# A change to a kernel

A Trainium2 kernel in raw Bass. Each change is traced through the code before it is run; then its result is given, and at the end why.

## The inputs

From the reference program:

~~~python
D_MODEL = 2048
BATCH = 1
SEQ = 256
DEPTH = 2
HEAD_DIM = 64
EPS = 1e-6
NEG = -1e30
A_WIDTH = D_MODEL // 2
A_BLOCKS = 16
A_BLOCK = A_WIDTH // A_BLOCKS
CONV_WIDTH = 4
RG_C = 8.0
B_HEADS = (D_MODEL // 2) // HEAD_DIM
B_WIDTH = B_HEADS * HEAD_DIM
DILATION_PAIRS = ((128, 1), (512, 4), (2048, 16))
EVEN_IN = 2 * A_WIDTH + 3 * B_WIDTH
EVEN_MIX = A_WIDTH + B_WIDTH
C_HEADS = D_MODEL // (2 * HEAD_DIM)
C_QK = HEAD_DIM
C_V = 2 * HEAD_DIM
ODD_IN = C_HEADS * (4 * C_QK + C_V)
ODD_MIX = C_HEADS * C_V
Q_BLOCK = 128
ROPE_THETA = 500000.0
ROT_DIM = HEAD_DIM // 4
D_FF = -(-8 * D_MODEL // (3 * 256)) * 256
N_EVEN = (DEPTH + 1) // 2
N_ODD = DEPTH // 2
kernel_name = "hybrid_rglru_dilated_diffattn_encoder"
~~~

The reference program's inputs, by name, type and shape:

~~~text
x: float32 [1, 256, 2048]
norm_mix_pre: float32 [2, 2048]
norm_mix_post: float32 [2, 2048]
norm_ffn_pre: float32 [2, 2048]
norm_ffn_post: float32 [2, 2048]
ev_w_in: float32 [1, 2048, 5120]
ev_conv_w: float32 [1, 4, 1024]
ev_conv_b: float32 [1, 1024]
ev_w_r: float32 [1, 2, 16, 64, 64]
ev_b_r: float32 [1, 2, 1024]
ev_w_i: float32 [1, 2, 16, 64, 64]
ev_b_i: float32 [1, 2, 1024]
ev_lam: float32 [1, 2, 1024]
ev_w_out: float32 [1, 2048, 2048]
od_w_in: float32 [1, 2048, 6144]
od_lam_q1: float32 [1, 64]
od_lam_k1: float32 [1, 64]
od_lam_q2: float32 [1, 64]
od_lam_k2: float32 [1, 64]
od_subln: float32 [1, 128]
od_w_out: float32 [1, 2048, 2048]
ffn_w_gate: float32 [2, 2048, 5632]
ffn_w_up: float32 [2, 2048, 5632]
ffn_w_down: float32 [2, 5632, 2048]
~~~

## The kernel

This version passes the check below. Parts that the changes do not touch are left out, as marked.

~~~python
import math
from contextlib import ExitStack
import numpy as np
import concourse.bass as bass
from concourse import mybir
F32 = mybir.dt.float32
F32R = mybir.dt.float32r
BF16 = mybir.dt.bfloat16
ALU = mybir.AluOpType
ACT = mybir.ActivationFunctionType
AX = mybir.AxisListType
P = 128
T = 256
NT = T // P
D = 2048
KC = 512
KT = KC // P
NC = D // KC
# ... lines 19 to 23 left out
AW = D // 2
AT = AW // P
CONV = 4
DFF = -(-8 * D // (3 * 256)) * 256
NF = DFF // KC
CV = 2 * HD
LAM_INIT = 0.8 - 0.6 * math.exp(-0.3)
SCRATCH = 1024
RAW, HI, LO = 3, 4, 3
# ... lines 33 to 38 stand in the diff
PAR = 3 * 2 * AT + (CONV + 1) * AT
C_LAM, C_BR, C_BI, C_CW, C_CB = 0, 2 * AT, 4 * AT, 6 * AT, 6 * AT + CONV * AT
HEADS_OF_GROUP = 8
SERIES = 9
class Task:
    def __init__(self, kind, b=0, layer=None, slot=None, passes=(0, 3), src=None, what=None, g=0, t=0, c=0, i=0,
                 n=0, u=0, s=0, head=0, head_free=0, v_group=0, evac=None):
        self.kind, self.b, self.layer = kind, b, layer
        self.slot, self.passes = slot, passes
        self.src, self.what = src, what
        self.g, self.t, self.c, self.i = g, t, c, i
        self.n, self.u, self.s = n, u, s
        self.head, self.head_free, self.v_group, self.evac = head, head_free, v_group, evac
        self.rope = 0
        self.hi = self.e = self.m = self.stat = self.sq = self.update = self.gained = None
        self.prev_pt = self.tok_free = self.stage_free = None
class Slot:
    def __init__(self, u, kg, n, first, last, w, cb=0, region="h", layer=0):
        self.u, self.n, self.first, self.last, self.layer = u, n, first, last, layer
        self.w, self.kg, self.cb, self.lhs = w, kg, cb, (region, kg)
        self.recurrent = w == "ev_out" and kg < 2
        self.adds, self.starts = w in ("ev_out", "od_out", "down"), w != "down" and kg == 0
        self.pre, self.early, self.mid, self.post = [], [], [], []
# ... lines 62 to 67 left out
        self.layer, self.tasks, self.peeled, self.loop, self.tail = layer, tasks, peeled, loop, tail
def ahead(u, lead):
    return u + 1 + min(lead, 1 + max(u, 0) // 2)
# ... lines 71 to 77 left out
        self.stat, self.update, self.squared, self.y_gained = {}, {}, {}, {}
# ... lines 79 to 81 left out
def mixer_slots(plan, layer):
    slots, evacs, b = [], {}, 2 * layer
    def unit(w, kg, cb, region, first, last):
        slots.append(plan.slot(w, kg, plan.n, first, last, cb=cb, region=region, layer=layer))
# ... lines 86 to 93 left out
    def put(slot, front=False, **what):
        task = Task(layer=layer, b=b, **what)
# ... lines 96 to 98 left out
        for kg in range(NC):
# ... lines 100 to 107 left out
    for kg in range(NC):
# ... lines 109 to 116 left out
        for kind, lag in (("s0", 0), ("pt", 1), ("pv", 2), ("s", 0)):
# ... lines 118 to 123 left out
    for g, start in enumerate(starts):
        kg = g + 2 if layer == 0 else g
# ... lines 126 to 129 left out
        for t in range(NT):
            s = n_in if kg == 2 else start + HEADS_OF_GROUP + 2
            task = Task("T", b, layer, src="tok", g=kg, t=t, head=last_head)
            slots[s].post.insert(t if kg == 2 else len(slots[s].post), task)
    plan.heads += HEADS_OF_GROUP * groups
    if layer == 0:
        slot_of = [(12, 17, 21, 25)[i // 2] + 2 * (i % 2) for i in range(AT)]
        for i, s in enumerate(slot_of):
# ... lines 138 to 142 left out
            put(s + 3 - i % 2, kind="rg_scan", i=i)
            if i + 2 < AT:
# ... lines 145 to 152 stand in the diff
        for i in range(4):
            put(PAR_SLOT + i, kind="par", i=i)
    for i, s in enumerate(KEYS_SLOT[layer]):
        put(s, kind="zero_keys", i=i)
    put(len(slots) - 12, kind="gains")
    slots[-12].post[-1].b = b + 1
    return slots
def half(slot, t, after_high=(), after_low=()):
    if not after_high and not after_low:
        return [Task("half", slot=slot, t=t)]
    high, low, rest = (Task("half", slot=slot, t=t, passes=(j, j + 1)) for j in range(3))
    return [high, *after_high, low, *after_low, rest]
def hi(u):
    return Task("hi", u=u)
def lo(u):
    return Task("lo", u=u)
def add_output(slot, t):
    return [Task("add_output", slot=slot, t=t)] if slot.adds else []
def run(slots):
# ... lines 172 to 198 stand in the diff
def boundary(b, before, after):
    update, turn, square = boundary_tasks(b)
# ... lines 201 to 204 left out
    tasks = [hi(u + 3)] + half(s0, 0) + [lo(u + 2)] + half(s1, 0) + half(s0, 1, [add(s1, 0), add(s0, 0)])
    tasks += [hi(u + 4), y_square(s1, 0)] + half(s2, 0, [lo(u + 3)]) + [add(s2, 0), y_square(s0, 0), add(s0, 1)]
    tasks += half(s1, 1) + half(s3, 0)
    tasks += [add(s1, 1), lo(u + 4), y_square(s2, 0), y_gain(1, 0), y_square(s0, 1), add(s3, 0), y_square(s1, 1), y_gain(0, 0), y_gain(1, 1, "dve"), y_gain(0, 1, "dve")]
    tasks += half(s2, 1, [y_square(s3, 0)]) + [rms_y(0), add(s2, 1), update(0, 0), hi(u + 5), y_square(s2, 1)]
    tasks += half(s3, 1)
    tasks += [update(1, 0), lo(u + 5), add(s3, 1), turn(0, 0), y_square(s3, 1), y_gain(2, 1), y_gain(2, 0), rms_y(1), turn(1, 0)]
    tasks += half(e, 0)
# ... lines 213 to 220 left out
def last_boundary(b, before):
    update, turn, square = boundary_tasks(b)
# ... lines 223 to 225 left out
    tasks = half(s0, 0) + [hi(u + 3), lo(u + 2)] + half(s1, 0) + [add(s0, 0), y_square(s0, 0), y_gain(0, 0)]
# ... lines 227 to 236 left out
def number(plan, tasks):
    for task in tasks:
# ... lines 239 to 257 left out
        elif task.kind in ("rms_x", "rms_y"):
# ... lines 259 to 261 left out
        elif task.kind in ("square", "y_square"):
# ... lines 263 to 272 left out
        if task.kind in ("evac", "silu"):
            task.stat = plan.stat["rms_x", task.b, 0]
        if task.kind == "update":
            if task.b:
                task.stat, task.update = plan.stat["rms_y", task.b, task.t], plan.updates
                task.m = plan.y_gained[task.b, task.c, task.t]
                plan.update[task.b, task.c, task.t] = plan.updates
                plan.updates += 1
        if task.kind in ("evac", "update", "pv", "s", "silu", "gate_up"):
            task.tok_free = [plan.read.get(("tok", t)) for t in range(NT)]
            task.stage_free = [plan.read.get(("stage", t)) for t in range(NT)]
        if task.kind == "s":
            task.prev_pt = plan.pt.get(task.n - 1)
# ... lines 286 to 292 stand in the diff
                task.e, task.m, task.hi = turn.e, turn.m, turn.src
def make_plan():
    plan, before = Plan(), None
    for layer in range(2):
        slots = mixer_slots(plan, layer)
        n_gate, n_up = plan.n, plan.n + 1
        head = [plan.slot(w, kg, n, kg == 0, kg == NC - 1, layer=layer)
                for w, n in (("gate", n_gate), ("up", n_up)) for kg in range(NC)]
        for b, part in ((2 * layer, slots), (2 * layer + 1, head)):
            for slot in part:
                slot.b = b
        head[NC - 1].post.append(Task("silu", 2 * layer + 1, n=n_gate, u=head[NC - 1].u))
        head[-1].post += [Task("gate_up", n=n_gate, u=head[-1].u), Task("gains", 2 * layer + 2)]
        start = boundary(2 * layer, before, slots[:NC]) if before else first_boundary(slots[:NC])
        tasks = (start + run(slots[NC:-NC]) + boundary(2 * layer + 1, slots[-NC:], head[:NC]) + run(head[NC:]))
        number(plan, tasks)
        plan.parts.append(Part(layer, tasks=tasks))
# ... lines 310 to 322 left out
        before = [plan.slot("down", 0, plan.n - NC + cb, True, True, cb=cb, region="y", layer=layer) for cb in range(NC)]
        for slot in before:
            slot.block_e, slot.block_m = plan.e - NT, plan.m - NT
    tasks = last_boundary(4, before)
    number(plan, tasks)
    plan.parts.append(Part(tasks=tasks))
    return plan
# ... lines 330 to 336 stand in the diff
    x_rows = x[0].rearrange("(t p) d -> p t d", p=P)
    out_rows = out[0].rearrange("(t p) d -> p t d", p=P)
    with ExitStack() as ctx:
        def sb(name, shape, dt=F32):
            return ctx.enter_context(nc.sbuf_tensor(name, shape, dt))
        def sem(name):
            return ctx.enter_context(nc.semaphore(name))
        raw = [sb(f"raw{i}", [P, KT, KC]) for i in range(RAW)]
        w_hi = [sb(f"w_hi{i}", [P, KT, KC], F32R) for i in range(HI)]
        w_lo = [sb(f"w_lo{i}", [P, KT, KC], F32R) for i in range(LO)]
        xs = sb("xs", [P, NT, D])
        yacc = sb("yacc", [P, NT, D])
        h_hi = sb("h_hi", [P, D // P, T], F32R)
        h_lo = sb("h_lo", [P, D // P, T], F32R)
# ... lines 351 to 355 left out
        gq = sb("gq", [P, D])
# ... lines 357 to 364 left out
        ident = sb("ident", [P, P])
# ... lines 366 to 373 left out
        pre = sb("pre", [P, 4, D // P])
        rgx = sb("rgx", [P, (RG_X - 2) * T])
        kz_flat = kz[:, :, :, :].rearrange("p k m t -> p (k m t)")
        post_gain = gq[:, :]
        keys = [gx[:, 0:D].rearrange("p (k m t) -> p k m t", k=KT, m=2), kz]
        xrT = gx[:, 0:AT * XP].rearrange("p (i t) -> p i t", i=AT)
        rg_w = [gq[:, 512 * i:512 * (i + 1)].rearrange("p (g f) -> p g f", g=4) for i in range(2)]
        rg_x = [gq[:, 1024 + T * i:1024 + T * (i + 1)] for i in range(2)]
        rg_x += [rgx[:, T * i:T * (i + 1)] for i in range(RG_X - 2)]
        rg_h = gq[:, 1536:2048].rearrange("p (d t) -> p d t", d=2)
        flat = yacc[:, :, :].rearrange("p t d -> p (t d)")
        halves = [flat[:, 2048 + 512 * i:2560 + 512 * i] for i in range(4)]
        for flat_buf in (qT[1][:, :, :].rearrange("p k t -> p (k t)"), kz_flat[:, KT * T:2 * KT * T]):
# ... lines 387 to 392 stand in the diff
        mx, nmx = small[:, 24:26], small[:, 26:28]
        den = [small[:, 28 + 2 * i:30 + 2 * i] for i in range(2)]
# ... lines 395 to 398 left out
        acc = [[ctx.enter_context(nc.psum_tensor(f"acc{i}{t}", [P, KC], F32)) for t in range(NT)] for i in range(2)]
        tp = [ctx.enter_context(nc.psum_tensor(f"tp{i}", [P, KT, P], F32)) for i in range(2)]
# ... lines 401 to 407 stand in the diff
        lo_done = sem("lo_done")
        half_done = sem("half_done")
        unit_done = sem("unit_done")
# ... lines 411 to 414 left out
        x_in = [sem(f"x_in{c}") for c in range(NC)]
        ident_in = sem("ident_in")
        par_in = sem("par_in")
        gain_in = sem("gain_in")
        pre_in = sem("pre_in")
# ... lines 420 to 428 left out
        upd_done = sem("upd_done")
# ... lines 430 to 445 left out
        zero_done = sem("zero_done")
# ... lines 447 to 468 left out
        def wait_product(eng, u, t, off=0):
            eng.wait_ge(unit_done if t else half_done, u + 1 + off)
        def operand(lhs, hi, k, t):
            region, kg = lhs
            if region == "y" and kg < 2:
                src = y_hi if hi else y_lo
            else:
                src, kg = (h_hi if hi else h_lo), kg - 2 * (region == "y")
            return src[:, kg * KT + k, t * P:(t + 1) * P]
        def region_of(task):
            t = task.t
            if task.src == "x" or task.g >= 2:
                kt = KT * (task.g if task.src == "x" else task.g - 2)
                return [b[:, kt:kt + KT, t * P:(t + 1) * P] for b in (h_hi, h_lo)]
            return [b[:, KT * task.g:KT * (task.g + 1), t * P:(t + 1) * P] for b in (y_hi, y_lo)]
        def input_tile(e, k):
            bank = tp[e % 2] if k < KT // 2 else (sc, pv)[e % 2][:, :, :].rearrange("p a (b c) -> p (a b) c", b=2)
            return bank[:, k, :]
# ... lines 487 to 494 stand in the diff
                sp.dma_start(raw[u % RAW][:, :, :], src.rearrange("(k p) n -> p k n", p=P)).then_inc(landed[u % RAW], 16)
# ... lines 496 to 501 stand in the diff
                                 (C_BI, ev_b_i[0].rearrange("d (i p) -> (d i) p", p=P)),
                                 (C_CW, ev_conv_w[0].rearrange("j (i p) -> (j i) p", p=P)),
                                 (C_CB, ev_conv_b[0].rearrange("(i p) -> i p", p=P))):
                    sp.dma_start(packed[row:row + src.shape[0], :], src).then_inc(par_in, 16)
                for i, src in enumerate((od_lam_q1, od_lam_k1, od_lam_q2, od_lam_k2)):
                    sp.dma_start(lqk[:, HD * i:HD * (i + 1)], src[0].partition_broadcast(P)).then_inc(par_in, 16)
                sp.dma_start(sub_gain[:, :], od_subln[0].partition_broadcast(P)).then_inc(par_in, 16)
                sp.dma_start(logc[:, :, :], log_count.rearrange("(t p) k -> p t k", p=P)).then_inc(par_in, 16)
                sp.dma_start(ropes[:, :, :], rope.rearrange("(t p) k -> p t k", p=P)).then_inc(par_in, 16)
            def recurrence_weights(i):
                for j, w in enumerate((ev_w_r, ev_w_i)):
                    for half in range(2):
                        p0 = HD * half
                        sp.dma_start(rg_w[i % 2][p0:p0 + HD, 2 * j:2 * j + 2, p0:p0 + HD],
                                      w[0, :, 2 * i + half].rearrange("d e f -> e d f")).then_inc(rgw_in[i % 2], 16)
            def gains(b):
                if b == 1:
                    sp.wait_ge(rg_out, RG_OUT * AT)
                else:
                    sp.wait_ge(yg_pool, plan.y_counts[b - 1]["pool"])
                    sp.wait_ge(yg_dve, plan.y_counts[b - 1]["dve"])
                post = norm_mix_post[b // 2] if b % 2 else norm_ffn_post[b // 2 - 1]
                sp.dma_start(post_gain, post.partition_broadcast(P)).then_inc(gain_in, 16)
            def load_slot(slot):
                block = NF - 1 if slot.w == "down" else slot.kg
                rows = slice(block * KC, (block + 1) * KC)
                src = weights[slot.w][slot.layer][rows, slot.cb * KC:(slot.cb + 1) * KC]
# ... lines 529 to 537 stand in the diff
                    load_slot(task.slot)
                elif task.kind == "gains":
# ... lines 540 to 550 stand in the diff
                elif task.kind == "store":
                    cols = slice(task.c * KC, (task.c + 2) * KC)
                    sp.wait_ge(upd_done, plan.update[4, task.c + 1, task.t] + 1)
                    sp.dma_start(out_rows[:, task.t, cols], xs[:, task.t, cols]).then_inc(stored, 16)
            for part in plan.parts:
# ... lines 556 to 559 left out
                wg, wu, wd = (weights[w][part.layer] for w in ("gate", "up", "down"))
                def body(base, cols, rows, it=0):
                    for i in range(2 * NC):
                        load(base.u + i, (wg if i < NC else wu)[(i % NC) * KC:(i % NC + 1) * KC, cols], it)
                    for cb in range(NC):
                        load(base.u + 2 * NC + cb, wd[rows, cb * KC:(cb + 1) * KC], it)
                body(part.peeled, slice(KC, 2 * KC), slice(0, KC))
                with sp.Fori(0, NF - 2) as it:
                    body(part.loop, bass.ds(it * KC + 2 * KC, KC), bass.ds(it * KC + KC, KC), it)
# ... lines 569 to 580 stand in the diff
                    act.wait_ge(unit_done, u - HI + 1 + 12 * it)
                act.activation(w_hi[u % HI][:, :, :], raw[u % RAW][:, :, :], ACT.Copy).then_inc(hi_done, 1)
            def square(task):
                if task.sq:
                    act.wait_ge(sq_done, task.sq)
                if task.kind == "y_square":
                    wait_acc(act, task.slot.n, task.t)
                    c, src, sums = task.slot.cb, yacc, ss_y
                elif task.b == 0:
                    act.wait_ge(x_in[task.c], 16)
                    c, src, sums = task.c, xs, ss_x
                else:
                    act.wait_ge(upd_done, task.update + 1)
                    act.wait_ge(var_done, task.stat + 1)
                    c, src, sums = task.c, xs, ss_x
                act.activation(junk[:, :], src[:, task.t, c * KC:(c + 1) * KC], ACT.Square,
                               accum_out=sums[:, task.t, c:c + 1]).then_inc(sq_done, 1)
            def operand_hi(task):
                act.wait_ge(tp_done, task.e + 1)
                act.activation(region_of(task)[0], tp[task.e % 2][:, :, :], ACT.Copy).then_inc(t_hi, 1)
            def evac(task):
                slot, n = task.n % 2, task.n
                for t in range(NT):
# ... lines 604 to 611 left out
                        if task.stage_free[t] is not None:
                            act.wait_ge(tp_done, task.stage_free[t] + 1)
                        dst = stage[:, t, :]
# ... lines 615 to 621 stand in the diff
                    kt = KT * task.g + k
                    act.activation(dst[:, k, :], input_tile(task.e, k), ACT.Copy,
                                   scale=pre[:, task.b, kt:kt + 1]).then_inc(x_hi, 1)
            def transposed(task):
# ... lines 626 to 633 left out
                if task.src == "gate":
                    dst = geluT[:, KT * task.g:KT * (task.g + 1), t0:t0 + P]
# ... lines 636 to 646 left out
                act.activation(dst, tp[task.e % 2][:, :, :], ACT.Copy).then_inc(tp_free[task.e % 2], 1)
# ... lines 648 to 670 left out
            def prob_transposed(task):
# ... lines 672 to 678 left out
                act.activation(flat_pt[:, 0:cols], flat_tp[:, 0:cols], ACT.Copy).then_inc(tp_free[task.e % 2], 1)
# ... lines 680 to 689 left out
            def parameters(i):
                if i == 0:
                    act.wait_ge(par_T, 1)
                    act.activation(par[:, :], sc[:, :, :].rearrange("p a b -> p (a b)")[:, 0:PAR], ACT.Copy).then_inc(par_sb, 1)
                elif i == 1:
                    act.wait_ge(prep_v, 1)
                    act.activation(poly[:, 0, :], poly[:, 1, :], ACT.Exp, scale=-1.0).then_inc(prep_a, 1)
                    act.wait_ge(prep_v, 4)
                    act.activation(lam_e, lam_s, ACT.Exp).then_inc(prep_a, 1)
            def gates(i):
# ... lines 700 to 705 left out
                for d in range(2):
                    col = AT * d + i
                    act.activation(r[:, d, :], sc[:, d, :], ACT.Tanh, scale=0.5, bias=par[:, C_BR + col:C_BR + col + 1]).then_inc(rg_act, 1)
                    act.activation(gate_i[:, d, :], pv[:, d, :], ACT.Tanh, scale=0.5, bias=par[:, C_BI + col:C_BI + col + 1]).then_inc(rg_act, 1)
                act.wait_ge(rg_act, RG_ACT * i + 4)
                for d in range(2):
                    col = AT * d + i
                    act.activation(a[:, d, :], r[:, d, :], ACT.Exp, scale=hc[:, 1, col:col + 1], bias=hc[:, 1, col:col + 1]).then_inc(rg_act, 1)
                    act.activation(tanh[:, d, :], r[:, d, :], ACT.Tanh, scale=hc[:, 0, col:col + 1], bias=hc[:, 0, col:col + 1]).then_inc(rg_act, 1)
# ... lines 715 to 718 left out
            def recurrence_hi(i):
                act.wait_ge(rg_out, RG_OUT * i + 1)
                act.activation(y_hi[:, i, :], rg_r[i % 2][:, 1, :], ACT.Copy).then_inc(rg_hi, 1)
            def task_of(task):
                if task.kind == "T":
                    transposed(task)
# ... lines 725 to 733 stand in the diff
                elif task.kind == "par":
                    parameters(task.i)
# ... lines 736 to 749 left out
            def silu(n, u, free, it=0):
                for t in range(NT):
                    wait_product(act, u, t, 12 * it)
                    free(t)
                    act.activation(stage[:, t, :], acc[n % 2][t][:, :], ACT.Silu, scale=rstd_x[:, t:t + 1]).then_inc(acc_free[n % 2][t], 1)
            def block_hi(base, it=0):
                for t in range(NT):
                    act.wait_ge(tp_done, base.e + t + 1 + NT * it)
                    act.activation(y_hi[:, 0:KT, t * P:(t + 1) * P], tp[t][:, :, :], ACT.Copy).then_inc(t_hi, 1)
            def body(base, it=0):
                block_hi(base, it)
                for i in range(12):
# ... lines 762 to 767 stand in the diff
                        task_of(task)
                    continue
                body(part.peeled)
                with act.Fori(0, NF - 2) as it:
                    body(part.loop, it)
# ... lines 773 to 801 stand in the diff
                    mm.then_inc(unit_done if t else half_done, 1)
            def unit(u, n, lhs, first, last, it=0, high=None, low=None):
                for t in range(NT):
                    product(u, n, lhs, first, last, t, it=it, high=high and high(t), low=low and low(t))
            def transposes(e, pieces, off=0):
                if e >= 2:
                    pe.wait_ge(tp_free[e % 2], e // 2 + off)
                for dst, src in pieces:
                    ins = pe.transpose(dst, src, ident[:, :])
                ins.then_inc(tp_done, 1)
            def quarter(e, src, t):
                return [(tp[e % 2][:, k, :], src[:, t, k * P:(k + 1) * P]) for k in range(KT)]
            def task_of(task):
                if task.kind == "half":
                    slot = task.slot
                    if slot.recurrent:
# ... lines 818 to 832 stand in the diff
                            pe.wait_ge(o_done, task.head + 1)
                        else:
                            pe.wait_ge(heads_done, task.g + 1)
                        src = tok
                    else:
                        src = stage
                        if task.src in ("q", "k"):
                            pe.wait_ge(rope_done, task.evac.rope + task.t + 1)
                        else:
                            wait_acc(pe, task.evac.n, task.t)
                    if task.src == "x":
                        transposes(task.e, [(input_tile(task.e, k), src[:, task.t, k * P:(k + 1) * P]) for k in range(KT)])
# ... lines 845 to 850 stand in the diff
                    i = task.i
                    pe.wait_ge(conv_done, i + 1)
# ... lines 853 to 861 left out
                elif task.kind == "s0":
# ... lines 863 to 873 left out
                    q, k, kt = qT[task.g % 2], keys[task.g % 2], task.i // 2
# ... lines 875 to 892 left out
                elif task.kind == "pv":
# ... lines 894 to 906 left out
                    else:
                        flat_pt, hd = probT[:, 0, :], task.i // 2
                        for j in range(2):
# ... lines 910 to 916 stand in the diff
                        task_of(task)
                    continue
# ... lines 919 to 922 left out
                def down(u, n, base, it=0):
                    for cb in range(NC):
                        unit(u + cb, n + cb, ("y", 0), True, True, it,
                             high=None if cb else lambda t: (t_hi, base.m + t + 1 + NT * it),
                             low=None if cb else lambda t: (tp_free[t], base.e // 2 + 1 + it))
                def body(base, it=0):
                    down_operand(base, it)
                    for i in range(2 * NC):
                        unit(base.u + i, base.n + i // NC, ("h", i % NC), i % NC == 0, i % NC == NC - 1, it)
                    down(base.u + 2 * NC, base.n + 2, base, it)
                body(part.peeled)
                with pe.Fori(0, NF - 2) as it:
                    body(part.loop, it)
# ... lines 936 to 944 stand in the diff
                    dve.wait_ge(unit_done, u - LO + 1 + 12 * it)
                dve.tensor_tensor(w_lo[u % LO][:, :, :], raw[u % RAW][:, :, :],
                                  w_hi[u % HI][:, :, :].bitcast(F32), ALU.subtract).then_inc(lo_done, 1)
            def operand_lo(e, m, hi_ap, lo_ap, it=0):
                dve.wait_ge(t_hi, m + 1 + NT * it)
                dve.tensor_tensor(lo_ap, tp[e % 2][:, :, :], hi_ap.bitcast(F32), ALU.subtract).then_inc(tp_free[e % 2], 1)
            def input_lo(task):
                hi_ap, lo_ap = region_of(task)
                for k in range(KT):
                    kt = KT * task.g + k
                    dve.wait_ge(x_hi, task.m + k // 2 * 2 + 2)
                    ins = dve.scalar_tensor_tensor(lo_ap[:, k, :], input_tile(task.e, k), pre[:, task.b, kt:kt + 1],
                                                   hi_ap[:, k, :].bitcast(F32), ALU.mult, ALU.subtract)
                ins.then_inc(tp_free[task.e % 2], 1)
            def mean(task):
                if task.kind == "rms_x":
# ... lines 961 to 965 left out
                    dve.wait_ge(rstd_done, task.stat - 2)
                dve.tensor_reduce(var, sums, AX.X, ALU.add).then_inc(var_part, 1)
# ... lines 968 to 975 stand in the diff
                dve.wait_ge(yg_pool if engine == "pool" else yg_dve, count + 1)
                cols = slice(task.c * KC, (task.c + 1) * KC)
                r = xs[:, task.t, cols]
                dve.scalar_tensor_tensor(r, yacc[:, task.t, cols], rstd_y[:, task.t:task.t + 1], r,
                                         ALU.mult, ALU.add).then_inc(upd_done, 1)
            def y_gain(task):
                dve.wait_ge(sq_done, task.sq)
                dve.wait_ge(gain_in, 16 * task.b)
                cols = slice(task.c * KC, (task.c + 1) * KC)
                y = yacc[:, task.t, cols]
                dve.tensor_tensor(y, y, post_gain[:, cols], ALU.mult).then_inc(yg_dve, 1)
            def add_output(n, u, cb, start, t, it=0):
                wait_product(dve, u, t, 12 * it)
                y, a = yacc[:, t, cb * KC:(cb + 1) * KC], acc[n % 2][t][:, :]
# ... lines 990 to 993 left out
            def softmax(task):
# ... lines 995 to 1009 left out
                dve.tensor_scalar(nmx, mx, -SCALE, None, ALU.mult).then_inc(nmx_done, 1)
            def difference(task):
# ... lines 1012 to 1017 left out
                dve.tensor_tensor(rden[:, 1:2], rden[:, 1:2], nlam, ALU.mult).then_inc(att_part, 1)
                dve.tensor_scalar(prob[:, 0, :], prob[:, 0, :], rden[:, 0:1], None, ALU.mult).then_inc(att_part, 1)
                dve.wait_ge(att_part, k + 3)
                dve.scalar_tensor_tensor(prob[:, 0, :], prob[:, 1, :], rden[:, 1:2], prob[:, 0, :], ALU.mult, ALU.add).then_inc(att_done, 1)
# ... lines 1022 to 1039 left out
            def heads_mean(g):
# ... lines 1041 to 1043 left out
                dve.tensor_scalar(sub_var, sub_ss, 1.0 / CV, EPS, ALU.mult, ALU.add).then_inc(sub_var_done, 1)
# ... lines 1045 to 1050 left out
            def decay(i):
                r, a, t = [buf[i % 2] for buf in (rg_r, rg_a, rg_t)]
                dve.wait_ge(rg_act, RG_ACT * (i + 1))
                dve.tensor_tensor(r[:, :, :], a[:, :, :], a[:, :, :], ALU.mult).then_inc(rg_decay, 1)
                dve.wait_ge(rg_decay, RG_DECAY * i + 1)
                dve.scalar_tensor_tensor(t[:, :, :], r[:, :, :], 1.0, t[:, :, :], ALU.add, ALU.mult).then_inc(rg_decay, 1)
            def scan(i):
                k = RG_SCAN * i
                gate_i, a, t = [buf[i % 2] for buf in (rg_i, rg_a, rg_t)]
                for d in range(2):
                    dve.scalar_tensor_tensor(gate_i[:, d, :], gate_i[:, d, :], 1.0, rg_x[i % RG_X], ALU.add, ALU.mult).then_inc(rg_scan, 1)
                dve.wait_ge(rg_scan, k + 2)
                dve.wait_ge(rg_root_done, i + 1)
                dve.scalar_tensor_tensor(gate_i[:, :, :], gate_i[:, :, :], 0.5, t[:, :, :], ALU.mult, ALU.mult).then_inc(rg_scan, 1)
# ... lines 1065 to 1067 left out
                dve.tensor_tensor_scan(rg_h[:, 0, :], a[:, 0, :], gate_i[:, 0, :], 0.0, ALU.mult, ALU.add).then_inc(rg_scan, 1)
                dve.tensor_tensor_scan(rg_h[:, 1, ::-1], a[:, 1, ::-1], gate_i[:, 1, ::-1], 0.0, ALU.mult, ALU.add).then_inc(rg_scan, 1)
            def recurrence_lo(i):
# ... lines 1071 to 1074 left out
                dve.tensor_tensor(r[:, 1, :], r[:, 0, :], geluT[:, i, :], ALU.mult).then_inc(rg_out, 1)
                dve.wait_ge(rg_hi, i + 1)
                dve.tensor_tensor(y_lo[:, i, :], r[:, 1, :], y_hi[:, i, :].bitcast(F32), ALU.subtract).then_inc(rg_out, 1)
            def task_of(task):
                if task.kind == "T":
# ... lines 1080 to 1083 left out
                elif task.kind == "update":
                    update(task)
                elif task.kind == "y_gain" and task.what == "dve":
                    y_gain(task)
# ... lines 1088 to 1101 stand in the diff
                        dve.wait_ge(rg_out, RG_OUT * AT)
                    add_output(slot.n, slot.u, slot.cb, slot.starts, task.t)
                elif task.kind == "difference":
# ... lines 1105 to 1159 left out
            def gate_up(n_gate, n_up, u, tok_free, it=0):
                for t in range(NT):
# ... lines 1162 to 1164 left out
                    dve.scalar_tensor_tensor(tok[:, t, :], acc[n_up % 2][t][:, :], rstd_x[:, t:t + 1], stage[:, t, :],
                                             ALU.mult, ALU.mult).then_inc(acc_free[n_up % 2][t], 1)
# ... lines 1167 to 1189 left out
        def _(pool):
            pool.memset(minus_half, -0.5).then_inc(zero_done, 1)
            pool.wait_ge(zero_done, 1)
# ... lines 1193 to 1197 left out
            def y_gain(task):
# ... lines 1199 to 1202 left out
                pool.tensor_tensor(y, y, post_gain[:, cols], ALU.mult).then_inc(yg_pool, 1)
            def rotate(task):
                for t in range(NT):
                    k = 3 * (task.rope + t)
                    wait_acc(pool, task.n, t)
                    if task.rope + t:
                        pool.wait_ge(rope_done, task.rope + t)
# ... lines 1210 to 1217 left out
                    pool.tensor_tensor(rot[:, 0], heads[:, :, 0:ROT], per_head(0, ROT), ALU.mult).then_inc(rope_part, 1)
                    pool.tensor_tensor(rot[:, 1, :, 0:h2], heads[:, :, h2:ROT], per_head(ROT, ROT + h2), ALU.mult).then_inc(rope_part, 1)
                    pool.tensor_tensor(rot[:, 1, :, h2:ROT], heads[:, :, 0:h2], per_head(ROT + h2, 2 * ROT), ALU.mult).then_inc(rope_part, 1)
                    pool.wait_ge(rope_part, k + 3)
                    pool.tensor_tensor(heads[:, :, 0:ROT], rot[:, 0], rot[:, 1], ALU.add).then_inc(rope_done, 1)
            def convolve(i):
                k = (2 * CONV - 2) * i
                if i == 0:
                    pool.wait_ge(zero_done, 5)
# ... lines 1227 to 1230 left out
                for t in range(NT):
                    wait_event(pool, plan.ready["xr", 0, i // KT, t])
# ... lines 1233 to 1235 left out
                def tap(j, dst):
# ... lines 1237 to 1239 left out
                    pool.tensor_scalar(dst, xrT[:, i, j:j + T], *args).then_inc(conv_part, 1)
# ... lines 1241 to 1269 left out
            for i in range(2):
                pool.memset(rg_w[i], 0.0).then_inc(zero_done, 1)
            pool.memset(xrT[:, :, 0:CONV // 2], 0.0).then_inc(zero_done, 1)
            pool.memset(xrT[:, :, CONV // 2 + T:XP], 0.0).then_inc(zero_done, 1)
# ... lines 1274 to 1281 left out
def rope_tables():
    inv = np.float32(500000.0) ** (-np.arange(0, ROT, 2, dtype=np.float32) / np.float32(ROT))
    angle = (np.arange(T, dtype=np.float32)[:, None] * inv[None, :]).astype(np.float32)
    cos, sin = np.cos(angle), np.sin(angle)
    return np.concatenate([cos, cos, -sin, sin], axis=1).astype(np.float32)
_INS = ["x", "norm_mix_pre", "norm_mix_post", "norm_ffn_pre", "norm_ffn_post", "ev_w_in", "ev_conv_w", "ev_conv_b",
        "ev_w_r", "ev_b_r", "ev_w_i", "ev_b_i", "ev_lam", "ev_w_out", "od_w_in", "od_lam_q1", "od_lam_k1",
        "od_lam_q2", "od_lam_k2", "od_subln", "od_w_out", "ffn_w_gate", "ffn_w_up", "ffn_w_down"]
def kernel(**inputs):
# ... lines 1291 to 1293 left out
    arrays = {name: np.ascontiguousarray(inputs[name]) for name in _INS}
    arrays["log_count"] = log_counts()
    arrays["rope"] = rope_tables()
# ... lines 1297 to 1302 stand in the diff
    trunk(nc, *args)
    result = run_bass_kernel_spmd(nc, [{f"in_{n}": a for n, a in arrays.items()}], core_ids=[0])
    return result.results[0]["out_0"]
~~~

## The check

Each version is built for the chip and then run in the instruction-level simulator with its race detector on. The run must end, and the outputs must be finite and agree with the reference within bounds. A version can fail by a data race, a semaphore race, a deadlock, NaN or inf, wrong values, a read of memory that it has not written, or a refusal by the build. The simulator fills memory that was never written with NaN and refuses most reads of bytes that still belong to an earlier tile.

## Change 1, to the kernel above

~~~diff
--- before.py
+++ after.py
@@ -33,6 +33,7 @@
 HI_LEAD, LO_LEAD = 3, 2
 PAR_SLOT = 6
 RG_FIRST = 8
+WARM_UP = 5
 RG_X = 6
 KEYS_SLOT = ((20, 31), (4,))
 XP = T + CONV - 1
@@ -145,8 +146,6 @@
                 put(s + RAW + 1, kind="gate_weights", i=i + 2)
         for i, s in enumerate(slot_of):
             put(s + 4 - i % 2, front=True, kind="rg_out", i=i)
-        for c in range(1, NC):
-            slots[c - 1].mid.append(Task("input", c=c))
         put(PAR_SLOT, kind="load_parameters")
         for i in range(2):
             put(PAR_SLOT + 2, kind="gate_weights", i=i)
@@ -172,27 +171,25 @@
     tasks = []
     for s in slots:
         tasks += s.pre + half(s, 0) + s.early
-        tasks += [hi(u) for u in range(ahead(s.u - 1, HI_LEAD), ahead(s.u, HI_LEAD))]
-        tasks += [lo(u) for u in range(ahead(s.u - 1, LO_LEAD), ahead(s.u, LO_LEAD))]
+        tasks += [hi(u) for u in range(max(1, ahead(s.u - 1, HI_LEAD)), ahead(s.u, HI_LEAD))]
+        tasks += [lo(u) for u in range(max(1, ahead(s.u - 1, LO_LEAD)), ahead(s.u, LO_LEAD))]
         tasks += add_output(s, 0) + s.mid + half(s, 1) + add_output(s, 1) + s.post
     return tasks
 def boundary_tasks(b):
     return (lambda c, t: Task("update", b, c=c, t=t), lambda c, t: Task("T", b, src="x", g=c, t=t),
             lambda c, t: Task("square", b, c=c, t=t))
 def first_boundary(slots):
-    update, turn, square = boundary_tasks(0)
-    for c in range(NC - 1):
-        slots[c].mid += [turn(c + 1, t) for t in range(NT)]
-        chunks = [0, 1] if c == 0 else [c + 1]
-        post = [square(c2, t) for c2 in chunks for t in range(NT)]
-        if c + 2 < NC:
-            post = [update(c + 2, t) for t in range(NT)] + post
-        else:
-            post.append(Task("rms_x", 0))
-        slots[c].post = post + slots[c].post
-    start = [Task("first_half"), update(0, 0), turn(0, 0), hi(0), lo(0), update(0, 1), update(1, 0), update(1, 1)]
-    start += half(slots[0], 0, [turn(0, 1)])
-    return start + run(slots)[1:]
+    square = boundary_tasks(0)[2]
+    for c in range(1, NC):
+        slots[c - 1].early.append(Task("input_T", c=c))
+    slots[2].early.append(Task("input", c=0))
+    slots[2].post = [square(0, t) for t in range(NT)] + slots[2].post
+    slots[3].early += [Task("input", c=c) for c in range(1, NC)]
+    slots[3].early += [square(c, t) for c in range(1, NC) for t in range(NT)]
+    slots[3].post.insert(0, Task("rms_x", 0))
+    start = [Task("first_unit")]
+    start += [Task("half", slot=slots[0], t=t, passes=(j, j + 1)) for j in range(3) for t in range(NT)]
+    return start + [task for task in run(slots) if not (task.kind == "half" and task.slot.u == 0)]
 def y_tasks(b):
     return (lambda slot, t: Task("add_output", slot=slot, t=t), lambda slot, t: Task("y_square", b, slot=slot, t=t),
             lambda t: Task("rms_y", b, t=t), lambda c, t, engine="pool": Task("y_gain", b, c=c, t=t, what=engine))
@@ -286,7 +283,9 @@
         if task.kind == "half" and not task.slot.recurrent:
             region, kg = task.slot.lhs
             key = ("x", task.slot.b) if region == "h" else ("y", task.slot.layer)
-            if task.slot.w == "down":
+            if region == "h" and task.slot.b == 0:
+                task.m, task.hi = KT * (kg + 1), "xT"
+            elif task.slot.w == "down":
                 task.e, task.m = task.slot.block_e + task.t, task.slot.block_m + task.t
             else:
                 turn = plan.source[(*key, kg, task.t)]
@@ -330,7 +329,7 @@
 def trunk(nc, x, norm_mix_pre, norm_mix_post, norm_ffn_pre, norm_ffn_post,
           ev_w_in, ev_conv_w, ev_conv_b, ev_w_r, ev_b_r, ev_w_i, ev_b_i, ev_lam, ev_w_out,
           od_w_in, od_lam_q1, od_lam_k1, od_lam_q2, od_lam_k2, od_subln, od_w_out,
-          ffn_w_gate, ffn_w_up, ffn_w_down, log_count, rope, identity, pre_T, out):
+          ffn_w_gate, ffn_w_up, ffn_w_down, log_count, rope, identity, pre_T, x_T, out):
     plan = make_plan()
     weights = {"ev_in": [ev_w_in[0]], "ev_out": [ev_w_out[0]], "od_in": [None, od_w_in[0]],
                "od_out": [None, od_w_out[0]], "gate": ffn_w_gate, "up": ffn_w_up, "down": ffn_w_down}
@@ -387,6 +386,7 @@
             halves += [flat_buf[:, 0:512], flat_buf[:, 512:1024]]
         halves = [part.rearrange("p (d t) -> p d t", d=2) for part in halves]
         rg_r, rg_i, rg_a, rg_t = [[halves[i], halves[4 + i]] for i in range(4)]
+        xT = flat.rearrange("p (k t) -> p k t", k=D // P)
         geluT = flat[:, 0:AT * T].rearrange("p (i t) -> p i t", i=AT)
         ss_y, ss_x = small[:, 0:8].rearrange("p (t c) -> p t c", t=2), small[:, 8:16].rearrange("p (t c) -> p t c", t=2)
         var_y, var_x, rstd_y, rstd_x = small[:, 16:18], small[:, 18:20], small[:, 20:22], small[:, 22:24]
@@ -401,7 +401,12 @@
         sc = ctx.enter_context(nc.psum_tensor("sc", [P, 2, T], F32))
         pv = ctx.enter_context(nc.psum_tensor("pv", [P, 2, T], F32))
         landed = [sem(f"landed{i}") for i in range(RAW)]
-        first_landed = sem("first_landed")
+        first_landed = [sem(f"first_landed{k}") for k in range(KT - 1)]
+        xT_first = sem("xT_first")
+        xT_in = [sem(f"xT_in{c}") for c in range(NC)]
+        x0_hi = sem("x0_hi")
+        xT_hi = sem("xT_hi")
+        xT_lo = sem("xT_lo")
         first_hi = sem("first_hi")
         first_lo = sem("first_lo")
         hi_done = sem("hi_done")
@@ -487,8 +492,8 @@
         @block.sync
         def _(sp):
             def load_first(src):
-                for ks, landed_half in ((slice(0, KT // 2), first_landed), (slice(KT // 2, KT), landed[0])):
-                    sp.dma_start(raw[0][:, ks, :], src.rearrange("(k p) n -> p k n", p=P)[:, ks, :]).then_inc(landed_half, 16)
+                for k in range(KT):
+                    sp.dma_start(raw[0][:, k, :], src[k * P:(k + 1) * P, :]).then_inc(first_landed[k] if k < KT - 1 else landed[0], 16)
             def load(u, src, it=0):
                 if u >= RAW:
                     sp.wait_ge(lo_done, u - RAW + 1 + 12 * it)
@@ -496,6 +501,9 @@
             def input_chunk(c):
                 cols = slice(c * KC, (c + 1) * KC)
                 sp.dma_start(xs[:, :, cols], x_rows[:, :, cols]).then_inc(x_in[c], 16)
+            def input_T(c):
+                tiles = slice(c * KT, (c + 1) * KT)
+                sp.dma_start(xT[:, tiles, :], x_T.rearrange("(k p) t -> p k t", p=P)[:, tiles, :]).then_inc(xT_in[c], 16)
             def load_parameters():
                 for row, src in ((C_LAM, ev_lam[0].rearrange("d (i p) -> (d i) p", p=P)),
                                  (C_BR, ev_b_r[0].rearrange("d (i p) -> (d i) p", p=P)),
@@ -529,9 +537,6 @@
                 if slot.u:
                     load(slot.u, src)
                 else:
-                    input_chunk(0)
-                    sp.dma_start(pre[:, :, :], pre_T).then_inc(pre_in, 16)
-                    sp.dma_start(ident[:, :], identity).then_inc(ident_in, 16)
                     load_first(src)
             def task_of(task):
                 if task.kind == "half" and task.t == 0 and task.passes[0] == 0:
@@ -540,11 +545,16 @@
                     gains(task.b)
                 elif task.kind == "input":
                     input_chunk(task.c)
+                    if task.c == 0:
+                        sp.dma_start(ident[:, :], identity).then_inc(ident_in, 16)
+                elif task.kind == "input_T":
+                    input_T(task.c)
                 elif task.kind == "load_parameters":
                     load_parameters()
                 elif task.kind == "gate_weights":
                     if task.i < 2:
                         sp.wait_ge(zero_done, 3)
+                        sp.wait_ge(unit_done, 1)
                     else:
                         sp.wait_ge(gates_done, task.i - 1)
                     recurrence_weights(task.i)
@@ -569,12 +579,14 @@
             sp.wait_ge(stored, 16 * NC)
         @block.scalar
         def _(act):
-            def first_half():
-                act.wait_ge(first_landed, 16)
-                act.activation(w_hi[0][:, 0:KT // 2, :], raw[0][:, 0:KT // 2, :], ACT.Copy).then_inc(first_hi, 1)
-            def rest_of_first():
-                act.wait_ge(landed[0], 16)
-                act.activation(w_hi[0][:, KT // 2:KT, :], raw[0][:, KT // 2:KT, :], ACT.Copy).then_inc(hi_done, 1)
+            def first_unit():
+                for k in range(KT):
+                    act.wait_ge(first_landed[k] if k < KT - 1 else landed[0], 16)
+                    act.activation(w_hi[0][:, k, :], raw[0][:, k, :], ACT.Copy).then_inc(hi_done if k == KT - 1 else first_hi, 1)
+            def chunk_hi(c):
+                act.wait_ge(xT_in[c], 16)
+                for kt in range(c * KT, (c + 1) * KT):
+                    act.activation(h_hi[:, kt, :], xT[:, kt, :], ACT.Copy, scale=pre[:, 0, kt:kt + 1]).then_inc(xT_hi, 1)
             def hi(u, it=0):
                 act.wait_ge(landed[u % RAW], 16 * (u // RAW + 1) + 16 * (12 // RAW) * it)
                 if u >= HI:
@@ -615,7 +627,6 @@
                     func = ACT.Gelu_apprx_tanh if task.what == "gate" else ACT.Copy
                     act.activation(dst, acc[slot][t][:, :], func, scale=rstd_x[:, t:t + 1]).then_inc(acc_free[slot][t], 1)
             def input_hi(task):
-                act.wait_ge(pre_in, 16)
                 act.wait_ge(tp_done, task.e + 1)
                 dst = region_of(task)[0]
                 for k in range(KT):
@@ -725,9 +736,11 @@
                 elif task.kind in ("square", "y_square"):
                     square(task)
                 elif task.kind == "hi":
-                    hi(task.u) if task.u else rest_of_first()
-                elif task.kind == "first_half":
-                    first_half()
+                    hi(task.u)
+                elif task.kind == "first_unit":
+                    first_unit()
+                elif task.kind == "input_T":
+                    chunk_hi(task.c)
                 elif task.kind == "silu":
                     act.wait_ge(rstd_done, task.stat + 1)
                     silu(task.n, task.u, lambda t: act.wait_ge(tp_done, task.stage_free[t] + 1))
@@ -762,6 +775,10 @@
                     hi(base.u + i + HI_LEAD, it)
                     if i == NC - 1:
                         silu(base.n, base.u + i, lambda t: act.wait_ge(acc_free[base.prev_up % 2][t], base.prev_up // 2 + 1 + 3 * it), it)
+            act.dma_start(pre[:, :, :], pre_T).then_inc(pre_in, 16)
+            act.dma_start(xT[:, 0, :], x_T[0:P, :]).then_inc(xT_first, 16)
+            act.dma_start(xT[:, 1:KT, :], x_T.rearrange("(k p) t -> p k t", p=P)[:, 1:KT, :]).then_inc(xT_in[0], 16)
+            act.wait_ge(pre_in, 16)
             for part in plan.parts:
                 if part.tasks:
                     for task in part.tasks:
@@ -773,29 +790,36 @@
                 block_hi(part.tail)
         @block.tensor
         def _(pe):
+            def warm_up():
+                pe.wait_ge(zero_done, 2)
+                for _ in range(WARM_UP):
+                    pe.matmul(acc[1][1][:, 0:T], gq[:, 0:P], gq[:, 0:T], start=True, stop=True)
+            def first_tile(j, k):
+                hi_tiles, lo_tiles = (first_hi, hi_done), (first_lo, lo_done)
+                if j == 0:
+                    pe.wait_ge(x0_hi, k + 1)
+                if j < 2:
+                    early, last = (hi_tiles, lo_tiles)[j]
+                    pe.wait_ge(*((early, k + 1) if k < KT - 1 else (last, 1)))
+                else:
+                    pe.wait_ge(xT_lo, k + 1)
             def product(u, n, lhs, first, last, t, passes=(0, 3), it=0, high=None, low=None):
                 hi_tile, lo_tile = w_hi[u % HI], w_lo[u % LO]
                 for j in range(*passes):
                     a, w = ((1, hi_tile), (1, lo_tile), (0, hi_tile))[j]
-                    if j == 0:
-                        if u:
-                            pe.wait_ge(hi_done, u + 1 + 12 * it)
-                        else:
-                            pe.wait_ge(first_hi, 1)
+                    if j == 0 and u:
+                        pe.wait_ge(hi_done, u + 1 + 12 * it)
                         if first and n >= 2:
                             pe.wait_ge(acc_free[n % 2][t], n // 2 + 3 * it)
                         if high:
                             pe.wait_ge(*high)
-                    elif j == 1:
-                        if u:
-                            pe.wait_ge(lo_done, u + 1 + 12 * it)
-                        else:
-                            pe.wait_ge(first_lo, 1)
-                    elif low:
+                    elif j == 1 and u:
+                        pe.wait_ge(lo_done, u + 1 + 12 * it)
+                    elif j == 2 and u and low:
                         pe.wait_ge(*low)
                     for k in range(KT):
-                        if u == 0 and k == KT // 2 and j < 2:
-                            pe.wait_ge(lo_done if j else hi_done, 1)
+                        if u == 0 and t == 0:
+                            first_tile(j, k)
                         mm = pe.matmul(acc[n % 2][t][:, :], operand(lhs, a, k, t), w[:, k, :],
                                        start=first and k == 0 and j == 0, stop=last and k == KT - 1 and j == 2)
                 if passes[1] == 3:
@@ -818,15 +842,18 @@
                         pe.wait_ge(rg_out, RG_OUT * KT * (slot.kg + 1))
                         product(slot.u, slot.n, slot.lhs, slot.first, slot.last, task.t, task.passes)
                         return
+                    if task.hi == "xT":
+                        product(slot.u, slot.n, slot.lhs, slot.first, slot.last, task.t, task.passes, high=(xT_hi, task.m - KT),
+                                low=(xT_lo, task.m))
+                        return
                     high = (x_hi, task.m + KT) if task.hi == "x" else (t_hi, task.m + 1)
                     product(slot.u, slot.n, slot.lhs, slot.first, slot.last, task.t, task.passes, high=high,
                             low=(tp_free[task.e % 2], task.e // 2 + 1))
                 elif task.kind == "T":
+                    if task.e == 0:
+                        pe.wait_ge(ident_in, 16)
                     if task.src == "x":
-                        if task.b:
-                            pe.wait_ge(upd_done, task.update + 1)
-                        else:
-                            pe.wait_ge(x_in[task.g], 16)
+                        pe.wait_ge(upd_done, task.update + 1)
                         src = xs[:, :, task.g * KC:(task.g + 1) * KC]
                     elif task.src == "tok":
                         if task.layer == 0:
@@ -845,6 +872,7 @@
                     else:
                         transposes(task.e, quarter(task.e, src, task.t))
                 elif task.kind == "par" and task.i == 0:
+                    pe.wait_ge(ident_in, 16)
                     pe.wait_ge(par_in, 16 * 12)
                     pe.transpose(sc[:, :, :].rearrange("p a b -> p (a b)")[:, 0:PAR], packed[0:PAR, :], ident[0:PAR, 0:PAR]).then_inc(par_T, 1)
                 elif task.kind == "rg_gates":
@@ -910,7 +938,7 @@
                             mm = pe.matmul(pv[:, 0, 0:CV], flat_pt[:, j * P:(j + 1) * P], v[:, j, hd * CV:(hd + 1) * CV],
                                            start=j == 0, stop=j == 1)
                     mm.then_inc(pv_done, 1)
-            pe.wait_ge(ident_in, 16)
+            warm_up()
             for part in plan.parts:
                 if part.tasks:
                     for task in part.tasks:
@@ -936,9 +964,24 @@
                 down_operand(part.tail)
         @block.vector
         def _(dve):
-            def lo_first(ks):
-                dve.tensor_tensor(w_lo[0][:, ks, :], raw[0][:, ks, :], w_hi[0][:, ks, :].bitcast(F32),
-                                  ALU.subtract).then_inc(lo_done if ks.start else first_lo, 1)
+            def tile_lo(kt):
+                dve.wait_ge(*((xT_hi, kt - KT + 1) if kt >= KT else (x0_hi, kt + 1)))
+                dve.scalar_tensor_tensor(h_lo[:, kt, :], xT[:, kt, :], pre[:, 0, kt:kt + 1], h_hi[:, kt, :].bitcast(F32),
+                                         ALU.mult, ALU.subtract).then_inc(xT_lo, 1)
+            def first_unit():
+                dve.wait_ge(pre_in, 16)
+                for k in range(KT):
+                    dve.wait_ge(xT_in[0] if k else xT_first, 16)
+                    dve.tensor_scalar(h_hi[:, k, :], xT[:, k, :], pre[:, 0, k:k + 1], None, ALU.mult).then_inc(x0_hi, 1)
+                for k in range(KT):
+                    dve.wait_ge(*((first_hi, k + 1) if k < KT - 1 else (hi_done, 1)))
+                    dve.tensor_tensor(w_lo[0][:, k, :], raw[0][:, k, :], w_hi[0][:, k, :].bitcast(F32),
+                                      ALU.subtract).then_inc(first_lo if k < KT - 1 else lo_done, 1)
+                for k in range(KT):
+                    tile_lo(k)
+            def chunk_lo(c):
+                for kt in range(c * KT, (c + 1) * KT):
+                    tile_lo(kt)
             def lo(u, it=0):
                 dve.wait_ge(hi_done, u + 1 + 12 * it)
                 if u >= LO:
@@ -968,8 +1011,6 @@
                 dve.wait_ge(var_part, task.stat + 1)
                 dve.tensor_scalar(var, var, 1.0 / D, EPS, ALU.mult, ALU.add).then_inc(var_done, 1)
             def update(task):
-                if task.b == 0:
-                    return
                 if task.c == 0:
                     dve.wait_ge(rstd_done, task.stat + 1)
                 engine, count = task.m
@@ -1088,14 +1129,11 @@
                 elif task.kind in ("rms_x", "rms_y"):
                     mean(task)
                 elif task.kind == "lo":
-                    if task.u:
-                        lo(task.u)
-                    else:
-                        dve.wait_ge(hi_done, 1)
-                        lo_first(slice(KT // 2, KT))
-                elif task.kind == "first_half":
-                    dve.wait_ge(first_hi, 1)
-                    lo_first(slice(0, KT // 2))
+                    lo(task.u)
+                elif task.kind == "first_unit":
+                    first_unit()
+                elif task.kind == "input_T":
+                    chunk_lo(task.c)
                 elif task.kind == "add_output":
                     slot = task.slot
                     if slot.w == "ev_out" and slot.starts:
@@ -1297,6 +1335,7 @@
     arrays["identity"] = np.eye(P, dtype=np.float32)
     pre = np.stack([arrays["norm_mix_pre"], arrays["norm_ffn_pre"]], axis=1)
     arrays["pre_T"] = np.ascontiguousarray(pre.reshape(4, D // P, P).transpose(2, 0, 1))
+    arrays["x_T"] = np.ascontiguousarray(arrays["x"][0].T)
     args = [nc.dram_tensor(f"in_{n}", a.shape, mybir.dt.from_np(a.dtype), kind="ExternalInput").ap()
             for n, a in arrays.items()]
     args.append(nc.dram_tensor("out_0", arrays["x"].shape, F32, kind="ExternalOutput").ap())
~~~

### Trace

1. The diff in order.
- `WARM_UP = 5`: a constant.
- `mixer_slots`: the `input` tasks leave `mid`.
- `run`: `max(1, ...)` on the hi and lo ranges.
- `first_boundary`: b=0 transposes go; `input_T`, `input`, `square`, `rms_x` are placed in slots 0 to 3; unit 0 runs pass by pass over both t.
- `number`: b=0 halves get `m = KT*(kg+1)`, `hi = "xT"`.
- `trunk`/`kernel`: new input `x_T`; `xT` is a view over all of `yacc`.
- Semaphores: `first_landed[0..2]`, `xT_first`, `xT_in[0..3]`, `x0_hi`, `xT_hi`, `xT_lo`.
- sync: four first loads, `input_T`, `identity` moved, `gate_weights` also waits `unit_done`.
- scalar: `first_unit`, `chunk_hi`, three DMAs and a `pre_in` wait up front.
- tensor: `warm_up` on `gq` and `acc[1][1]`, `first_tile`, moved `ident_in` waits.
- vector: `first_unit`, `tile_lo`, `chunk_lo`.

2. Does the range change lose a tile? `ahead(-1, 3)` = 0 + min(3, 1) = 1, so `max(1, ...)` changes nothing. Slot 0 gives hi(1), lo(1); slot 1 gives 2; slot 2 gives 3, 4; slot 3 gives 5. Unit 0 comes from `first_unit`. Each unit is made once, so `hi_done` and `lo_done` reach u+1 after unit u.

3. Unit 0 weights. Four DMAs fill `raw[0][:, k, :]`, one semaphore each: k=0..2 on `first_landed[k]`, k=3 on `landed[0]`. No two DMAs in flight share a count. ScalarE copies tile k after its own wait and raises `first_hi` to 1, 2, 3, then `hi_done` to 1. VectorE waits `first_hi >= k+1` or `hi_done >= 1`, subtracts, and raises `first_lo` 1..3 then `lo_done` 1. load(3) waits `lo_done >= 1` and brings `landed[0]` to 32, which hi(3) expects: 16*(3//3+1) = 32. The counts agree.

4. Unit 0 operand. ScalarE's DMAs fill `xT[:, 0, :]` (`xT_first`) and `xT[:, 1:4, :]` (`xT_in[0]`). VectorE waits `pre_in`, then the right one of these, and writes `h_hi[:, k, :]`, `x0_hi` = k+1. `tile_lo(k)` reads that same-engine result: is it fenced? It waits `(x0_hi, kt + 1)`, a semaphore wait, which the Trainium skill (the VectorE page) names as a cure for a stale same-engine read after write. All operands are SBUF, start at partition 0 and are 4-byte; h_lo and h_hi are F32R, a dtype VectorE already writes for `w_lo`.

5. Unit 0 on TensorE. Tasks are j=0 (t=0, t=1), j=1 (0, 1), j=2 (0, 1). At t=0, j=0 waits `x0_hi >= k+1` and `first_hi >= k+1` (k=3: `hi_done >= 1`); j=1 waits `first_lo` or `lo_done`; j=2 waits `xT_lo >= k+1`. The t=1 task follows on the same queue and inherits them. Does interleaving two open groups clear bits? `acc[0][0]` and `acc[0][1]` are [128, 512] fp32, a bank each; `start` is set only at k=0, j=0. The increments come only where `passes[1] == 3`: `half_done` 1 and `unit_done` 1. The filter removes unit 0's halves from `run(slots)`, so they are not issued twice, and load_first fires only for t=0, passes[0]==0.

6. Later units. kg=1: high is `(xT_hi, 8-4 = 4)`, low `(xT_lo, 8)`. `chunk_hi(1)` raises `xT_hi` 1..4 for kt 4..7, and `tile_lo(4)` waits `xT_hi >= 1`. kg=3: 12 and 16, the totals made. kg=0 at u=4: `xT_hi >= 0` and `xT_lo >= 4`; is `h_hi` chunk 0 then ordered? TensorE already waited `x0_hi >= 4` in unit 0. Ordered.

7. Deadlock walk. Sync: load_first, input_T(1), load(1), input_T(2), load(2), input_T(3), input(0), ident, load(3) on `lo_done >= 1`, inputs 1..3, load(4) on `lo_done >= 2`. ScalarE: first_unit, chunk_hi(1), hi(1), chunk_hi(2), hi(2), chunk_hi(3), hi(3), hi(4) on `unit_done >= 1`, squares of chunk 0, then squares 1..3 on `x_in`. VectorE: first_unit, chunk_lo(1), lo(1), chunk_lo(2), lo(2), chunk_lo(3), lo(3) on `unit_done >= 1`, lo(4) on `unit_done >= 2`. Unit 1 needs only `xT_hi` 4, `xT_lo` 8, `hi_done` 2, `lo_done` 2, all earlier in those streams. Inputs 1..3 depend only on `lo_done` 1. No cycle.

8. `xT` overlays all of `yacc`, hence `geluT` (first 2048) and the first four of the `rg_*` halves. Can a later writer hit xT before its last read? The last reader is `chunk_lo(3)`, raising `xT_lo` to 16. Unit 3 waits 16 on TensorE; `geluT` writes follow a transpose's `tp_done` of a later evacuation, so they are behind it. Parameter loads at slot 6 follow load(6), which waits `lo_done >= 4`, and lo(3) comes after chunk_lo(3) on VectorE; even a buffer aliased there would be safe. The gates come from slot 12 on. Closed.

9. `warm_up` reads `gq[:, 0:256]`. Who writes it? `minus_half` makes `zero_done` 1, then `rg_w[0]` = gq 0..511 makes 2, `rg_w[1]` 3, xrT 4 and 5, matching the waits for 3 and 5. So 2 covers the bytes. Lines 1193 to 1197 are left out, but those totals leave no room for another increment. The next writer is the `gate_weights` DMA; `sp.wait_ge(unit_done, 1)` orders it, since matmuls complete in program order. Output is `acc[1][1]`; n=1 later restarts it with `start` on the same engine. Moving width 256, weights 128, both plain F32, are legal.

10. Statistics. `square` at b=0 waits `x_in[c]`, and `rms_x` is first in `slots[3].post`, after all eight squares. The evacuation needs `plan.stat["rms_x", 0, 0]` numbered before it; its placing is left out, but unit 3 closes the first group, and evac reads both t after `half(s, 1)`, so `insert(0)` precedes it. `update` at b=0 was a no-op, and its numbering acts only under `if task.b`.

11. Removed waits. Ident: PE now waits `ident_in` at the `T` with e=0 and at `par` 0; a `pt` needs q and k transposed first, so a T comes first. Removing eight x transposes shifts e by 8: parity of `tp` and the `e // 2` bases hold, since both sides use the numbered e. `pre_in` is waited at ScalarE's start, before `input_hi`. `x_in` in `T`: only b >= 1 remains.

12. Arguments. `x_T` is inserted after `pre_T` in `arrays` and in `trunk`'s list before `out`. `arrays["x"][0].T` is [2048, 256]; `xT` is [128, 16, 256], and 16*256 = 4096 fills `flat`. Row k*128+p lands at partition p, tile k, matching `pre[:, 0, kt]`. No SBUF is added.

13. Weighing. No fault was met. The riskiest new access is the warm-up's read of `gq` against the gate-weight DMA, closed by `sp.wait_ge(unit_done, 1)`; next is `xT` over `yacc`, closed by the `xT_lo` wait of 16 in unit 3. Left-out numbering lines carry the remaining doubt. The forecast is that it passes.

Verdict before the run: it passes the check (chance of passing: 87 in 100).

### Result

The version passed the check.

## Why change 1 passed

A near version failed with a semaphore race:

~~~text
SemaphoreRace: Activation (I-673) increments semaphore 111:xT_hi from 4 to 5 and is not ordered after PE (I-2629)'s wait for it >= 1, which can be met by DVE (I-10007) (incremented it to 1) and also by this update: on hardware the wait may pass after either.
~~~

From that version to this one:

~~~diff
--- before.py
+++ after.py
@@ -405,4 +405,5 @@
         xT_first = sem("xT_first")
         xT_in = [sem(f"xT_in{c}") for c in range(NC)]
+        x0_hi = sem("x0_hi")
         xT_hi = sem("xT_hi")
         xT_lo = sem("xT_lo")
@@ -797,5 +798,5 @@
                 hi_tiles, lo_tiles = (first_hi, hi_done), (first_lo, lo_done)
                 if j == 0:
-                    pe.wait_ge(xT_hi, k + 1)
+                    pe.wait_ge(x0_hi, k + 1)
                 if j < 2:
                     early, last = (hi_tiles, lo_tiles)[j]
@@ -843,5 +844,5 @@
                         return
                     if task.hi == "xT":
-                        product(slot.u, slot.n, slot.lhs, slot.first, slot.last, task.t, task.passes, high=(xT_hi, task.m),
+                        product(slot.u, slot.n, slot.lhs, slot.first, slot.last, task.t, task.passes, high=(xT_hi, task.m - KT),
                                 low=(xT_lo, task.m))
                         return
@@ -965,5 +966,5 @@
         def _(dve):
             def tile_lo(kt):
-                dve.wait_ge(xT_hi, kt + 1)
+                dve.wait_ge(*((xT_hi, kt - KT + 1) if kt >= KT else (x0_hi, kt + 1)))
                 dve.scalar_tensor_tensor(h_lo[:, kt, :], xT[:, kt, :], pre[:, 0, kt:kt + 1], h_hi[:, kt, :].bitcast(F32),
                                          ALU.mult, ALU.subtract).then_inc(xT_lo, 1)
@@ -972,5 +973,5 @@
                 for k in range(KT):
                     dve.wait_ge(xT_in[0] if k else xT_first, 16)
-                    dve.tensor_scalar(h_hi[:, k, :], xT[:, k, :], pre[:, 0, k:k + 1], None, ALU.mult).then_inc(xT_hi, 1)
+                    dve.tensor_scalar(h_hi[:, k, :], xT[:, k, :], pre[:, 0, k:k + 1], None, ALU.mult).then_inc(x0_hi, 1)
                 for k in range(KT):
                     dve.wait_ge(*((first_hi, k + 1) if k < KT - 1 else (hi_done, 1)))
~~~

The place most easily broken is the count that releases `h_hi` tiles to TensorE and VectorE, because two engines fill them. `dve.tensor_scalar(h_hi[:, k, :], ...)` writes tiles 0 to 3. ScalarE's `chunk_hi` writes tiles 4 to 15 after waiting only for its own loads, so nothing orders it behind VectorE's four writes.

The near version counted both on `xT_hi`. Its message says DVE's step to 1 and Activation's step from 4 to 5 can each meet PE's wait for >= 1, which fits `pe.wait_ge(xT_hi, k + 1)` at k = 0. The rule comes from the message: an increment by another engine that is ordered neither after the wait nor after the increments the wait counts may meet it. On a chip TensorE could then read tile 0 before VectorE writes it (not run).

Here `.then_inc(x0_hi, 1)` gives VectorE its own semaphore, waited on by `pe.wait_ge(x0_hi, k + 1)` and by `tile_lo` for kt below 4. `xT_hi` is raised by ScalarE alone, and both users subtract KT: kg = 1 waits for 4, kg = 3 for 12, and `tile_lo(4)` for 1. Unit 4 (kg = 0) waits for `xT_hi` >= 0, which holds nothing back, but TensorE already saw `x0_hi` reach 4 in unit 0.

The trace in hindsight. The forecast was right. Steps 4 to 6 carry it: they count `x0_hi` to 4 from VectorE and `xT_hi` from 1 in `chunk_hi(1)`, and see that unit 4's zero wait is covered by unit 0. They never ask what would follow if both engines raised one semaphore, and step 13 ranks the `gq` read and the `yacc` overlay as riskiest instead. Step 9 infers from totals that the left-out Pool lines add no `zero_done` increment, and step 10 infers that `rms_x` is numbered before an evacuation whose placing is left out. The pass shows that the checker found no fault at either place.

To carry over. When a change lets a second engine produce part of a buffer, list every engine that increments each semaphore counting its tiles; unless their increments are ordered or every wait counts all of them, give each producer its own semaphore and rebase every wait threshold.
